# A change to a kernel

A Trainium2 kernel in raw Bass. Each change is traced through the code before it is run; then its result is given, and at the end why.

## The inputs

From the reference program:

~~~python
D_MODEL = 1024
BATCH = 1
SEQ = 512
DEPTH = 1
DEC_BATCH = 8
DEC_SEQ = 8
PAST_LEN = 2048
PAGE_SIZE = 128
N_HEADS = 8
HEAD_DIM = 64
N_KV_HEADS = 2
Q_PER_KV = N_HEADS // N_KV_HEADS
ATTN_WIDTH = N_HEADS * HEAD_DIM
CMP_BLOCK = 64
TOP_K_BLOCKS = 16
WINDOW = 512
WIN_QBLK = 128
SLC_QBLK = 32
FORCE_SCORE = 1.0e4
POOL_WIDTH = D_MODEL - ATTN_WIDTH
POOL_WINDOWS = (2, 4, 8, 16)
N_POOL_GROUPS = len(POOL_WINDOWS)
POOL_GROUP_WIDTH = POOL_WIDTH // N_POOL_GROUPS
POOL_BUF = max(POOL_WINDOWS) - 1
KV_COLS = 2 * N_KV_HEADS * HEAD_DIM
GATE_COLS = 3 * N_HEADS
IN_COLS = ATTN_WIDTH + 3 * KV_COLS + GATE_COLS + POOL_WIDTH
N_EXPERT_GROUPS = 4
EXPERTS_PER_GROUP = 4
N_EXPERTS = N_EXPERT_GROUPS * EXPERTS_PER_GROUP
D_EXPERT = 512
TOP_K_EXPERTS = 2
EPS = 1e-6
NEG = -1e30
kernel_name = 'hymba_nsa_pool_hmoe_step'
~~~

The reference program's inputs, by name, type and shape:

~~~text
x_prompt: float32 [1, 512, 1024]
x_sample: float32 [8, 8, 1024]
cache_cmp_kv: float32 [160, 128, 2, 2, 64]
cache_slc_kv: float32 [160, 128, 2, 2, 64]
state_win_kv: float32 [8, 512, 2, 2, 64]
state_pool: float32 [8, 15, 512]
page_table: int32 [8, 16]
norm1_g: float32 [1024]
w_in: float32 [1024, 1816]
q_norm_g: float32 [64]
k_norm_cmp_g: float32 [64]
k_norm_slc_g: float32 [64]
k_norm_win_g: float32 [64]
cmp_pos_emb: float32 [64, 64]
w_cmp_k: float32 [64, 64, 64]
w_cmp_v: float32 [64, 64, 64]
pool_w: float32 [4, 128, 128]
pool_scale: float32 [512]
w_out: float32 [1024, 1024]
norm2_g: float32 [1024]
w_router_group: float32 [1024, 4]
w_router_expert: float32 [1024, 16]
w_gate: float32 [16, 1024, 512]
w_up: float32 [16, 1024, 512]
w_down: float32 [16, 512, 1024]
~~~

## The kernel

This version passes the check below. Parts that the changes do not touch are left out, as marked.

~~~python
from contextlib import ExitStack
import concourse.bass as bass
import numpy as np
from concourse import mybir
F32 = mybir.dt.float32
I32 = mybir.dt.int32
ACT = mybir.ActivationFunctionType
ALU = mybir.AluOpType
X = mybir.AxisListType.X
P = 128
D = 1024
KC = D // P
SEQ, DB, DS, PAST = 512, 8, 8, 2048
NS = DB * DS
NT = SEQ + NS
TILES = 5
ROWS = [P, P, P, P, NS]
H, HD, KVH, G = 8, 64, 2, 4
# ... lines 19 to 22 left out
NBP = SEQ // 64
# ... lines 24 to 28 left out
NE, NG, EPG, DE = 16, 4, 4, 512
HALF = DE // 2
CAP = 640
MORE = CAP // P - 1
SEATS = 96
BERTH = P - SEATS
TRIO = SEATS // BERTH
NJ = NE // (TRIO + 1) * TRIO
FIRST = NE * SEATS
# ... lines 38 to 45 left out
FINAL = (0, 1, 2, 3)
# ... lines 47 to 52 left out
BESIDE = 2 * (SIDE - 1)
# ... lines 54 to 66 left out
def spread(ap, axis, n):
    shape = list(ap.shape)
    shape[axis] = n
    return ap.broadcast_to(shape)
# ... lines 71 to 97 left out
def place_loads():
    idle = [(0, i, s) for i, s in enumerate((2, 3, 4, 5, 1, 0, 6, 7))]
    placed, uses = {}, [0] * 8
    for n, (e, m, done) in enumerate(matrix_loads()):
        idle.sort()
        after, _, slot = idle.pop(0)
# ... lines 104 to 126 left out
DVE_MEAN, DVE_INVERSE, DVE_KEYS, DVE_TURN, DVE_PROMPT, DVE_LOGITS, DVE_PROBS, DVE_SCORE = 1, 2, 4, 4, 5, 7, 9, 11
DVE_PC, DVE_PC_MAX, DVE_PC_SLOPE, DVE_PC_SUM, DVE_PC_SHARE, DVE_MASK, DVE_VALUES, DVE_OWN = 11, 13, 14, 16, 17, 18, 21, 24
ACT_ROOT, ACT_EXP, ACT_PC_EXP, ACT_VALUES, ACT_TURNED = 1, 8, 15, 25, 26
def psum_plan():
    plan, used, nxt = {}, [0] * 8, [0]
    def add(name, bank=None, pool=8):
        if bank is None:
            bank = nxt[0] % pool
            nxt[0] = bank + 1
        plan[name] = (bank, used[bank])
        used[bank] += 1
# ... lines 138 to 146 left out
    for par in range(2):
        add(("cmp", 0, par), bank=6 + par)
# ... lines 149 to 152 left out
    for i in range(TILES):
        add(("qT", i), bank=(0, 2, 4)[i % 3])
        add(("kT", i), bank=(1, 3, 5)[i % 3])
    add("gate_rows", bank=4)
    nxt[0] = 0
    for u in range(AHEAD):
        for k in range(KVH):
            add(("p_s", u, k), bank=k)
    for u in range(NP + 3):
        if u + AHEAD < NP:
            for k in range(KVH):
                add(("p_s", u + AHEAD, k), bank=k)
        if u < NP:
            for k in range(KVH):
                add(("p_T", u, k), bank=2 + k)
        for at, names in ((PE_KEY_MEAN, [("key_norm", 5)]), (PE_LOGITS, [("cmp_s", 4)]), (PE_PC, [("pc_s", 5)]), (PE_SUM, [("cmp_sum", 4)]),
                          (PE_VALUES, [("vcT", 5)]), (PE_TURNED, [("pc_T", 4)])):
            if u == at:
                for name, b in names:
                    add(name, bank=b)
        for r, d in compress_steps(u):
            if r == 1 and d == 0:
                add(("cmp", 1, 0), bank=4)
                add(("cmp", 1, 1), bank=5)
        w = fourth_at(u, 6)
        if w is not None:
            add(("p_w", w), bank=6 + w % 2)
        w = fourth_at(u, 2)
        if w is not None:
            add(("p_o", w), bank=6 + w % 2)
# ... lines 183 to 218 left out
        for half in range(2):
# ... lines 220 to 240 left out
def hybrid_step(nc, a, out, scratch):
    with ExitStack() as ctx:
        def sb(name, shape, dt=F32):
            return ctx.enter_context(nc.sbuf_tensor(name, shape, dt))
        def sem(name):
            return ctx.enter_context(nc.semaphore(name))
        def sems(name, n):
            return [sem(f"{name}{i}") for i in range(n)]
        bank = [ctx.enter_context(nc.psum_tensor(f"bank{i}", [P, 512], F32)) for i in range(8)]
        EXPERT_BANKS = (bank[0], bank[1]), (bank[2], bank[3]), (bank[7], bank[3]), bank[4], (bank[5], bank[6])
        plan, used = psum_plan()
        full, free = sems("bank_full", 8), sems("bank_free", 8)
        def ps(name):
            return bank[plan[name][0]]
# ... lines 255 to 258 left out
        def filled(eng, name):
            b, n = plan[name]
            eng.wait_ge(full[b], n + 1)
        def taken(eng, name):
            b, n = plan[name]
            eng.wait_ge(free[b], n + 1)
# ... lines 265 to 268 left out
        def view(t, o, *shape):
            n = int(np.prod(shape))
            v = t[:, o:o + n]
            if len(shape) == 2:
                v = v.rearrange("p (a b) -> p a b", b=shape[1])
            if len(shape) == 3:
                v = v.rearrange("p (a b c) -> p a b c", b=shape[1], c=shape[2])
# ... lines 276 to 278 left out
        xh = sb("xh", [P, TILES, D])
        amT = sb("amT", [P, KC, NT])
        queries_bias = sb("queries_and_bias", [P, G * SEQ + PAST])
# ... lines 282 to 284 left out
        kTs = sb("kTs", [P, NT])
        kTw = sb("kTw", [P, NT])
        KCT = sb("KCT", [P, NBALL])
        VC = sb("VC", [P, 2, P])
# ... lines 289 to 305 left out
        qT = view(queries_bias, 0, G, SEQ)
        slc_bias = view(queries_bias, G * SEQ, PAST)
        xflat = xh[:, :, :].rearrange("p a b -> p (a b)")
        aflat = amT[:, 0:4, :].rearrange("p a b -> p (a b)")
        qflat = view(queries_bias, 0, G * SEQ)
# ... lines 311 to 319 left out
        dT = view(aflat, 512, NT)
        sel = view(aflat, 512 + NT, PAIRS, P)
# ... lines 322 to 335 left out
        def chunk_free(eng, r, d):
            n = r * (HD - 1) + d - RING
            if d < RING:
                if r:
                    for par in range(2):
                        filled(eng, ("cmp", 0, par))
            else:
                eng.wait_ge(chunk_used, n + 1)
# ... lines 344 to 421 left out
        nmax = sb("nmax", [1, 1], I32)
        seat_table = sb("seat_table", [P, 4])
        seat_idx = sb("seat_idx", [P, 2], I32)
        def expert_area(o, *shape):
            return view(arena, (SLC + o) % (6 * 4096), *shape)
# ... lines 427 to 438 left out
        ytok = [view(pflat, 5 * D + (TRIO + 2) * DE, D), view(queries, 0, D)]
# ... lines 440 to 445 left out
        same_token, token_diagonal, spot_of_sample = pflat[:, 8704:8704 + P], pflat[:, 8704 + P:8960], VC[:, 0, 0:NS]
        seat_rows, other_rows = (view(pflat, (2 + i) * D, D) for i in range(2))
# ... lines 448 to 467 left out
        st_res = sem("results_stored")
# ... lines 469 to 525 left out
        y_taken = sem("expert_rows_copied")
        st_y = sems("expert_rows_stored", 2)
        y_ld = sems("expert_rows_gathered", TILES)
        y_ready = sem("result_rows_ready")
# ... lines 530 to 540 left out
        o_p = sem("more_product_done")
        o_y = sem("more_rows_copied")
        o_st = sem("more_rows_stored")
        o_yl = sem("more_rows_gathered")
        o_add = sem("more_rows_added")
# ... lines 546 to 551 left out
        early_added = sem("gathered_rows_added")
        last_full = sem("last_shares_and_products_full")
        ld_seat = sem("seat_tables_and_rows_moved")
# ... lines 555 to 559 left out
            return k if half == 0 else HALF_PAGES + (k + 1) % HALF_PAGES
        def second_page(half, k):
            return HALF_PAGES + k if half == 0 else k
        def value_pages(b, half, k):
            first, second = first_page(half, k), second_page(half, k)
            head = page_values[b % 4][:, first * P:first * P + HD]
            return bass.AP(head.tensor, head.offset, [head.ap[0], ((second - first) * P + HD, KVH), (1, HD)])
        def key_buffer(t, j):
            return kb[(10 * t + j) % 8]
        def key_buffer_free(eng, t, j):
            n = 10 * t + j - 8
            if n >= 0:
                t0, j0 = n // 10, n % 10
                for name in [("win_s", t0)] if j0 >= 8 else [("slc_s", t0, j0 // 4, half) for half in range(2)]:
                    filled(eng, name)
# ... lines 575 to 582 stand in the diff
            def load_x(i, signal):
                src = a["x_prompt"][0, i * P:(i + 1) * P, :] if i < 4 else a["x_sample"].rearrange("b q d -> (b q) d")
                sp.dma_start(xh[0:ROWS[i], i, :], src).then_inc(signal, 16)
                if i == 4 and signal is ld_x[4]:
                    sp.dma_start(xh[NS:P, i, :], src).then_inc(signal, 16)
            load_x(0, ld_x[0])
            sp.dma_start(ident, a["c_mats"][:, 0, :]).then_inc(ld_c0, 16)
            def load_win(c, k0=0, k1=KC, signal=None):
                src = a["w_in"].rearrange("(k p) c -> p k c", p=P)[:, k0:k1, c * WC:(c + 1) * WC]
                sp.dma_start(w_in[c % 2][:, k0:k1, :], src).then_inc(signal or ld_win[c % 2], 16)
            load_win(0, 0, KC // 4, ld_half)
            load_win(0, KC // 4, KC // 2, ld_sel)
            load_x(1, ld_x[1])
            load_win(0, KC // 2, KC)
            for i in range(2, TILES):
# ... lines 598 to 601 left out
            for j, name in enumerate(("q_norm_g", "k_norm_slc_g", "k_norm_win_g")):
# ... lines 603 to 622 left out
            def load_cmp(b, kv):
                for k, number in enumerate(sp_pages[b]):
                    page = sp.snap(number, min_val=0, max_val=a["cache_cmp_kv"].shape[0] - 1)
                    src = a["cache_cmp_kv"][bass.ds(page, 1), :, kv:kv + 1, :, :].rearrange("a p c h d -> (a p) (c h d)")
# ... lines 627 to 650 left out
            def store(dst, src, signal=st_out):
                sp.dma_start(dst, src).then_inc(signal, 16)
# ... lines 653 to 678 left out
            def load_slc(b, first, count):
                for k, number in enumerate(sp_pages[b]):
                    page = sp.snap(number, min_val=0, max_val=a["cache_cmp_kv"].shape[0] - 1)
                    src = a["cache_slc_kv"][bass.ds(page, 1), :, first:first + count, :, :].rearrange("a p c h d -> (a p) c (h d)")
# ... lines 683 to 731 left out
                slot = placed[e, m][0]
                if m < 2:
                    dst = wslot[slot].rearrange("p (k f) -> p k f", k=KC)
                    src = (a["w_gate"], a["w_up"])[m][e].rearrange("(p k) f -> p k f", p=P)
                else:
                    dst = wslot[slot].rearrange("p (k f) -> p k f", k=DE // P)
                    src = a["w_down"][e].rearrange("(k p) f -> p k f", p=P)
                if after:
                    sp.wait_ge(product, after)
                sp.dma_start(dst, src).then_inc(ld_w[slot], 16)
            for n, (e, m, _) in enumerate(matrix_loads()):
                if n == 2:
                    sp.wait_ge(a_ready, PAIRS)
                if n == 5:
                    filled(sp, ("h", TILES - 1, 1))
# ... lines 747 to 752 stand in the diff
                with sp.Fori(0, NE) as e:
                    sp.wait_ge(o_p, e * MORE)
                    for j in range(3):
                        if j < 2:
                            dst = wslot[j].rearrange("p (k f) -> p k f", k=KC)
                            src = (a["w_gate"], a["w_up"])[j][bass.ds(e, 1), :, :].rearrange("a (p k) f -> p (a k) f", p=P)
                        else:
# ... lines 760 to 768 stand in the diff
            sp.wait_ge(st_out, 16 * (N_OUT + 1))
        @block.tensor
        def _(pe):
            pe.wait_ge(ld_c0, 16)
            def xT(i):
                n = ROWS[i]
                pe.wait_ge(ld_x[i], 16 if i < 4 else 32)
                for half in range(2):
                    opened(pe, ("xT", i, half))
                    for k in range(4):
                        c = (half * 4 + k) * P
                        last = pe.transpose(ps(("xT", i, half))[:, k * P:k * P + n], xh[0:n, i, c:c + P], ident[0:n, 0:n])
                    written(last, ("xT", i, half))
            xT(0)
            for c in range(4):
                for i in range(TILES):
                    n = ROWS[i]
                    if c == 0:
                        for half in range(2):
# ... lines 788 to 793 left out
                    for k in range(KC):
# ... lines 795 to 800 left out
                        for q in range(2 if i == 4 else 0):
                            last = pe.matmul(ps(("in", c, i))[NS * q:NS * q + NS, 0:WH], xnT[:, k, SEQ:NT],
# ... lines 803 to 807 left out
            def compress(r, d):
# ... lines 809 to 816 left out
                for par in range(2):
                    rows = slice(64 * par, 64 * par + 64)
                    for g in range(2):
                        last = pe.matmul(ps(("cmp", r, par))[64 * g:64 * g + 64, 0:2 * SIDE], w_cmp[r][rows, d, :],
                                         chunks[r][d % RING][rows, g, :], start=d == 0, stop=d == HD - 1)
# ... lines 822 to 831 left out
            for g in range(4):
# ... lines 833 to 850 left out
                written(pe.matmul(ps(("mix_p", g))[:, :], pool_w[:, g, :], dT[:, 0:SEQ], start=True, stop=True), ("mix_p", g))
                opened(pe, ("mix_s", g))
                written(pe.matmul(ps(("mix_s", g))[:, 0:NS], pool_w[:, g, :], dT[:, SEQ:NT], start=True, stop=True), ("mix_s", g))
            pe.wait_ge(q_ready, 1)
            pe.wait_ge(k_ready, 4 * TILES)
            for i in range(TILES):
# ... lines 857 to 862 left out
                for j, c in enumerate((CSLC, CWIN)):
# ... lines 864 to 873 left out
            def beside(u):
# ... lines 875 to 878 left out
                if u == PE_LOGITS:
# ... lines 880 to 882 left out
                    for t in range(PAIRS):
                        for s in range(2):
                            b = 2 * t + s
                            for h in range(KVH):
                                rows, q = slice(64 * h, 64 * h + 64), rows_of(s, h)
                                last = pe.matmul(ps("cmp_s")[q, t * NBS:(t + 1) * NBS], QS[rows, t, q], KCT[rows, b * NBS:(b + 1) * NBS],
# ... lines 889 to 934 left out
            def p_scores(u):
# ... lines 936 to 938 left out
                for k in range(KVH):
                    rows = slice(64 * k, 64 * k + 64)
                    opened(pe, ("p_s", u, k))
                    written(pe.matmul(ps(("p_s", u, k))[:, 0:n], qT[rows, g, i * P:(i + 1) * P], kt[rows, 0:n], start=True, stop=True),
# ... lines 943 to 988 left out
            def scores_of(t, name, keys_at, n):
                opened(pe, name)
                for s in range(2):
                    for h in range(KVH):
                        rows, q = slice(64 * h, 64 * h + 64), rows_of(s, h)
                        last = pe.matmul(ps(name)[q, 0:n], QS[rows, t, q], keys_at(s)[rows, :], start=True, stop=True)
                written(last, name)
            def s_scores(t):
# ... lines 997 to 1016 left out
                def scores(n):
# ... lines 1018 to 1023 left out
                    for s in range(2):
                        for h in range(KVH):
                            q = rows_of(s, h)
                            for half in range(2):
                                rows = slice(64 * half, 64 * half + 64)
                                last = pe.matmul(ps(names[half])[q, :], QS[rows, t, q], key_buffer(t, 4 * n + 2 * s + (h ^ half))[rows, :],
# ... lines 1030 to 1036 left out
                scores_of(t, ("new_s", t), lambda s: kTs[:, SEQ:NT], NS)
                scores_of(t, ("neww_s", t), lambda s: kTw[:, SEQ:NT], NS)
# ... lines 1039 to 1123 left out
            def projected_sample():
                for half in range(2):
                    opened(pe, ("h", 4, half))
                for k in range(KC):
                    for half in range(2):
                        last = pe.matmul(ps(("h", 4, half))[NS * half:NS * half + NS, :], amT[:, k, SEQ:NT],
# ... lines 1130 to 1139 left out
            def rows_T(i):
                n = ROWS[i]
                pe.wait_ge(h_ready, i + 1)
                for half in range(2):
                    opened(pe, ("nT", i, half))
                    for k in range(4):
                        c = (half * 4 + k) * P
                        last = pe.transpose(ps(("nT", i, half))[:, k * P:k * P + n], xh[0:n, i, c:c + P], ident[0:n, 0:n])
# ... lines 1148 to 1198 left out
            more = crowded(pe)
# ... lines 1200 to 1222 left out
            def both(j, m, dst, rows, c, start, stop):
                own, shared = (wslot[placed[e, m][0]][:, c] for e in experts_of(j))
                for q in range(TRIO + 1):
                    part = slice(BERTH * q, BERTH * (q + 1))
                    ins = pe.matmul(dst[part, :], rows[:, part], own if q < TRIO else shared, start=start, stop=stop)
# ... lines 1228 to 1258 left out
            def down_product(j, between):
                loaded(j, 2)
                pe.wait_ge(ht_taken, j + 1)
                for half in range(2):
                    if half:
                        between()
                    if j:
                        pe.wait_ge(y_taken, 2 * j - 1 + half)
# ... lines 1267 to 1270 left out
            pe.wait_ge(routed, routed_at("last_shares"))
            for n in range(2 * TILES):
                c = n % 2 * TILES + n // 2
                last = pe.matmul(BH[:, 0:2], picks[n], last_columns[:, :, c], start=n == 0, stop=n == 2 * TILES - 1)
            last.then_inc(last_full, 1)
            gathered_T(0)
            order = product_order()
            for n, (m, j) in enumerate(order):
                def between():
                    if (m, j) == (0, 0):
                        gathered_T(1)
                    if n == 2:
                        pe.wait_ge(last_ready, 2)
                        pe.matmul(BH[:, P:2 * P], ones, token_diagonal, start=True, stop=True).then_inc(last_full, 1)
                    if n + 1 < len(order) and order[n + 1][0] == 2 and order[n + 1][1] < NJ - 1:
                        hidden_T(order[n + 1][1])
# ... lines 1287 to 1293 stand in the diff
                        n = e * MORE + t
                        pe.wait_ge(o_xg, n * 16 + 16)
                        for k in range(KC):
                            ins = pe.transpose(BX[k // 4][:, k % 4 * P:(k % 4 + 1) * P], chunk_of(xg[0], k), ident)
                        ins.then_inc(o_x, 1)
                        pe.wait_ge(o_w, e * 48 + 48)
                        pe.wait_ge(o_xc, n * 2 + 2)
                        for j in range(2):
                            for k in range(KC):
                                ins = pe.matmul((BG[0], BU[0])[j][:, :], xgT[0][:, k, :], wslot[j][:, k * DE:(k + 1) * DE],
                                                start=k == 0, stop=k == KC - 1)
                        ins.then_inc(o_gu, 1)
                        pe.wait_ge(o_he, n + 1)
                        for k in range(DE // P):
                            ins = pe.transpose(BH[:, k * P:(k + 1) * P], sg[0][:, k * P:(k + 1) * P], ident)
                        ins.then_inc(o_ht, 1)
                        pe.wait_ge(o_hc, n + 1)
                        for half in range(2):
                            for k in range(DE // P):
                                c = k * D + half * 512
# ... lines 1314 to 1324 stand in the diff
                filled(sc, name)
                return sc.activation(dst, ps(name)[:, :].rearrange("p (k t) -> p k t", k=4)[:, :, 0:n], ACT.Copy)
            sc.dma_start(g1[:, :], a["norm1_g"].rearrange("(k p) -> p k", p=P), allow_slow_non_contiguous=True).then_inc(ld_g1, 16)
            sc.wait_ge(cleared, 2)
            for i in range(TILES):
                sc.wait_ge(ld_x[i], 16 if i < 4 else 32)
                if i:
                    sc.wait_ge(act_sq, i)
                sc.activation(view(pflat, 0, D), xh[:, i, :], ACT.Square, accum_out=st[:, i:i + 1]).then_inc(act_sq, 1)
            sc.wait_ge(ms_ready, 1)
            sc.activation(st[:, 16:21], st[:, 8:13], ACT.Sqrt).then_inc(rt_ready, 1)
            sc.wait_ge(ms_ready, 2)
            for c in range(4):
                for i in range(TILES):
                    n = ROWS[i]
# ... lines 1340 to 1359 left out
            for g in range(4):
# ... lines 1361 to 1363 left out
                read(sc.activation(dT[:, 0:SEQ], ps(("pool_p", g))[:, :], ACT.Copy), ("pool_p", g))
                filled(sc, ("mix_p", g))
                read(sc.activation(amT[:, 4 + g, 0:SEQ], ps(("mix_p", g))[:, :], ACT.Copy, scale=cols[:, 1 + g:2 + g]), ("mix_p", g))
# ... lines 1367 to 1472 left out
            for i in range(TILES):
                n = ROWS[i]
                if i == 4:
# ... lines 1476 to 1478 left out
                    sc.sem_inc(h_moved, 1)
# ... lines 1480 to 1482 left out
                sc.activation(proj[0:n, 0:2, CU:CU + 512], xh[0:n, i, :].rearrange("p (k c) -> p k c", k=2), ACT.Square,
# ... lines 1484 to 1489 left out
                sc.activation(normed(i)[0:n, :], xh[0:n, i, :], ACT.Copy, scale=rstd[0:n, 1, i:i + 1])\
# ... lines 1491 to 1502 left out
            def down_taken(j):
                if j >= 2:
                    sc.wait_ge(st_y[j % 2], j // 2 * 32)
                for half in range(2):
                    sc.wait_ge((down_half, product)[half], (j + 1, after(2, j))[half])
                    sc.activation(ytok[j % 2][:, half * 512:(half + 1) * 512], BY[half][:, :], ACT.Copy).then_inc(y_taken, 1)
                    if j + 1 < NJ:
                        c = slice(half * 512, (half + 1) * 512)
                        sc.wait_ge(y_taken, j * 2 + half + 1)
                        sc.dma_start(scratch["y"].rearrange("(r j) d -> r j d", j=NJ - 1)[0:P, j, c], ytok[j % 2][:, c])\
                            .then_inc(st_y[j % 2], 16)
            more = crowded(sc)
            for m, j in product_order():
                if (m, j) == (0, NJ - 1):
                    sc.wait_ge(ld_seat, 48)
                    sc.activation(seat_rows, seat_rows, ACT.Copy, scale=seat_table[:, 2:3]).then_inc(sg_ready, 1)
# ... lines 1519 to 1522 left out
            with sc.If(more):
                with sc.Fori(0, NE) as e:
                    with sc.Fori(0, MORE) as t:
                        n = e * MORE + t
# ... lines 1527 to 1532 left out
                        sc.wait_ge(o_p, n + 1)
# ... lines 1534 to 1537 left out
                        dst = scratch["more_y"].rearrange("(r e) d -> r e d", e=NE)[bass.ds(t * P, P), bass.ds(e, 1), :]
                        sc.dma_start(dst, more_rows.rearrange("p (a d) -> p a d", a=1)).then_inc(o_st, 16)
        @block.vector
        def _(ve):
            steps = [0]
            def link(ins):
                steps[0] += 1
                ins.then_inc(dve, 1)
                ve.wait_ge(dve, steps[0])
# ... lines 1547 to 1600 left out
            for g in range(4):
# ... lines 1602 to 1604 left out
                read(ve.tensor_copy(dT[:, SEQ:NT], ps(("pool_s", g))[:, 0:NS]), ("pool_s", g))
                filled(ve, ("mix_s", g))
                read(ve.tensor_scalar(amT[:, 4 + g, SEQ:NT], ps(("mix_s", g))[:, 0:NS], cols[:, 1 + g:2 + g], None, ALU.mult),
                     ("mix_s", g))
            def raw(r):
                for par in range(2):
# ... lines 1611 to 1613 left out
                    for g in range(2):
                        rows = slice(64 * g, 64 * g + 64)
                        last = ve.tensor_scalar((kcr, vcr)[r][64 * par:64 * par + 64, g * BESIDE:(g + 1) * BESIDE],
                                                ps(name)[rows, 0:BESIDE], posc[rows, par:par + 1], None, ALU.add)
# ... lines 1618 to 1626 left out
            ve.wait_ge(dve, steps[0])
# ... lines 1628 to 1632 left out
            def turned(src, dst, prompt_at, signal, halves=range(2)):
                s4 = src.rearrange("p (g n h) -> p g n h", g=2, h=2)
                pages_at = dst[:, 0:DB * NBS].rearrange("p (g n r) -> p g n r", g=2, r=2)
                for h in halves:
                    for par in range(2):
                        at, of = slice(64 * h, 64 * h + 64), slice(64 * par, 64 * par + 64)
                        ve.tensor_copy(pages_at[at, :, :, par], s4[of, :, 0:NPAGES // 2, h]).then_inc(signal, 1)
                        blocks = s4[of, :, NPAGES // 2:SIDE - 1, h].rearrange("p (a g) n -> p a g n", a=1)
                        to = prompt_at.rearrange("p (a g n r) -> p a g n r", g=2, n=2, r=2)[at, :, :, :, par]
                        ve.tensor_copy(to, spread(blocks, 1, to.shape[1])).then_inc(signal, 1)
            def queries_of_sample(part):
                taken(ve, ("qT", 4))
                for h, half in share([(h, half) for h in range(KVH) for half in range(2)], AHEAD, part):
# ... lines 1646 to 1651 left out
            def beside(u):
                if u == DVE_MEAN:
# ... lines 1654 to 1656 left out
                    ve.sem_inc(kc_ms, 1)
                if DVE_INVERSE <= u < DVE_INVERSE + 2:
                    ve.wait_ge(kc_rt, 1)
                    part = slice((u - DVE_INVERSE) * BESIDE, (u - DVE_INVERSE + 1) * BESIDE)
                    link(ve.reciprocal(ktmp[:, part], ktmp[:, part]))
# ... lines 1662 to 1723 left out
                if u == DVE_OWN:
                    filled(ve, "vcT")
                    rows = slice(0, H * NBP)
                    values = spread(ps("vcT")[rows, 2 * P:3 * P].rearrange("p (a k d) -> p a k d", a=1, k=KVH), 1, G)
                    own = spread(table["own"][rows].rearrange("p (g k a) -> p g k a", g=G, a=1), 3, HD)
                    ve.tensor_tensor(Vblk[rows, :].rearrange("p (g k d) -> p g k d", g=G, k=KVH), values, own, ALU.mult).then_inc(vb, 1)
# ... lines 1730 to 1736 left out
                if u == DVE_MASK + PAIRS + 2:
# ... lines 1738 to 1740 left out
                    for s in range(2):
                        for h, places in enumerate((((0, 0, half), (half, half + 2, half - 2), (NBS - 2, half, 2)), ((0, half, half), (half, 0, half)))):
# ... lines 1743 to 1749 left out
            def logits_of(u):
                i, g, b = pairs[u]
                n = (i + 1) * P
                for k in range(KVH):
# ... lines 1754 to 1757 left out
                    read(ve.tensor_tensor_reduce(pS[u % 4][:, k, 0:n], ps(("p_s", u, k))[:, 0:n], dist[:, SEQ - n:SEQ], -SLOPES[g + G * k], 3e38,
# ... lines 1759 to 1766 left out
            def share_of(w):
# ... lines 1768 to 1772 left out
                if b == 0:
                    read(ve.tensor_tensor(first, first, share, ALU.mult), ("p_w", w))
                    taken(ve, ("p_w", w))
                    ve.sem_inc(p_a, 1)
# ... lines 1777 to 1813 left out
            def result_of(p):
                filled(ve, ("a_T", p))
                for h in range(KVH):
                    q = slice(64 * h, 64 * h + 64)
                    o = amT[q, 0:4, SEQ + 16 * p:SEQ + 16 * p + 16].rearrange("p g (s q) -> p s g q", s=2)
# ... lines 1819 to 1822 left out
                ve.sem_inc(a_ready, 1)
# ... lines 1824 to 1827 left out
            for t in range(PAIRS + 1):
# ... lines 1829 to 1858 left out
                if t == 0:
                    for g in range(G):
                        filled(ve, ("pc_o", g))
                        read(ve.tensor_tensor(amT[:, g, 0:SEQ], ps(("pc_o", g))[:, :], amT[:, g, 0:SEQ], ALU.add), ("pc_o", g))
                        taken(ve, ("pc_o", g))
                        ve.sem_inc(p_a, 1)
# ... lines 1865 to 1913 left out
            def residual(i):
                n = ROWS[i]
                for half in range(2):
                    x = xh[0:n, i, half * 512:(half + 1) * 512]
# ... lines 1918 to 1924 left out
                ve.sem_inc(h_ready, 1)
# ... lines 1926 to 1983 left out
            ve.tensor_scalar(beyond, pos, float(SEATS), 8.0 * P, ALU.is_ge, ALU.mult)
            link(ve.scalar_tensor_tensor(row, in_fourth, float(SEATS), pos, ALU.mult, ALU.add))
# ... lines 1986 to 2000 left out
            link(ve.tensor_copy(nmax[:, :], r1[5][0:1, 0:1]))
            ve.sem_inc(routed, 1)
# ... lines 2003 to 2015 left out
            ve.sem_inc(routed, 1)
# ... lines 2017 to 2025 left out
            ve.sem_inc(routed, 1)
# ... lines 2027 to 2051 left out
            def last_seats():
                ve.wait_ge(last_full, 1)
# ... lines 2054 to 2056 left out
                link(ve.tensor_scalar(seat_idx[:, 0:1], last_shift, float(UNUSED), None, ALU.add))
                ve.tensor_scalar(spot_of_sample, table["row"][:, 0:NS], last_at, last_share, ALU.is_equal, ALU.mult).then_inc(last_ready, 1)
                ve.tensor_scalar(token_diagonal, ident, last_token, None, ALU.mult).then_inc(last_ready, 1)
            def seats_of_same_token():
                ve.wait_ge(last_full, 2)
                ve.tensor_scalar(same_token, BH[:, P:2 * P], last_token, last_share, ALU.is_equal, ALU.mult).then_inc(last_ready, 1)
            def seat_indices():
                ve.wait_ge(ld_seat, 32)
                ve.tensor_copy(seat_idx[:, 1:2], seat_table[:, 0:1]).then_inc(routed, 1)
            def gathered_rows(i):
                n = ROWS[i]
                ve.wait_ge(y_ld[i], 32)
                for k in range(2):
                    link(ve.scalar_tensor_tensor(xh[0:n, i, :], yb[i][k][0:n, :], gates1[0:n, k, i:i + 1], xh[0:n, i, :],
                                                 ALU.mult, ALU.add))
# ... lines 2072 to 2081 stand in the diff
            link(ve.scalar_tensor_tensor(slot_f, pos, float(NE), which, ALU.mult, ALU.add))
            link(ve.tensor_copy(slot_i[:, :, :], slot_f))
            link(ve.scalar_tensor_tensor(over_f, row, NJ - 1.0, job, ALU.mult, ALU.add))
            link(ve.tensor_tensor(over_f, over_f, is_last, ALU.subtract))
            link(ve.tensor_scalar(row_i[:, 0], over_f, EARLY - 1.0, None, ALU.min))
            link(ve.tensor_scalar(not_last, is_last, -1.0, 1.0, ALU.mult, ALU.add))
            other = by_token[:, :, 0]
            link(ve.tensor_tensor(other, over_f[:, 0], over_f[:, 1], ALU.subtract))
            link(ve.tensor_tensor(other, other, not_last[:, 0], ALU.mult))
            link(ve.tensor_tensor(other, other, over_f[:, 1], ALU.add))
            link(ve.tensor_scalar(other, other, EARLY - 1.0, None, ALU.min))
            ve.tensor_copy(by_token[:, :, 2], st[:, 16:16 + TILES])
            ve.memset(by_token[:, :, 3], 0.0)
            link(ve.tensor_scalar(over_f, slot_f, -float(FIRST), None, ALU.add))
            link(ve.tensor_scalar(row_i[:, 1], over_f, 0.0, None, ALU.max))
            link(ve.tensor_scalar(inside[:, :, :], over_f, 0.0, None, ALU.is_lt))
            link(ve.tensor_tensor(gates1[:, :, :], gates2[:, :, :], inside[:, :, :], ALU.mult))
            link(ve.tensor_tensor(gates2[:, :, :], gates2[:, :, :], gates1[:, :, :], ALU.subtract))
            link(ve.tensor_tensor(gates1[:, :, :], gates1[:, :, :], not_last, ALU.mult))
            link(ve.tensor_tensor(by_token[:, :, 1], gates1[:, 0, :], gates1[:, 1, :], ALU.add))
            ve.sem_inc(routed, 1)
# ... lines 2103 to 2109 stand in the diff
            for n, (m, j) in enumerate(order):
                if n + 1 < len(order) and order[n + 1][0] == 2:
                    if m == 1 and order[n + 1][1] == j:
                        gathered_rows(0)
                        hidden(j)
                        hidden_taken(j)
                        continue
                    hidden_taken(order[n + 1][1])
                if m == 1:
                    hidden(j)
                if n == 2:
                    seats_of_same_token()
                if m == 2 and j + TRIO < NJ:
# ... lines 2123 to 2141 stand in the diff
                        ve.wait_ge(o_x, n + 1)
                        ve.tensor_tensor(xgT[0][:, 4:8, :], BX[1][:, :].rearrange("p (k t) -> p k t", k=4), bc(g2_rows[:, 4:8], P), ALU.mult)\
                            .then_inc(o_xc, 1)
                        ve.wait_ge(o_gu, n + 1)
                        ve.wait_ge(o_sg, n + 1)
                        ve.tensor_tensor(sg[0], sg[0], BU[0][:, :], ALU.mult).then_inc(o_he, 1)
                        ve.wait_ge(o_ht, n + 1)
                        ve.tensor_copy(heT[0], BH[:, :].rearrange("p (k t) -> p k t", k=4)).then_inc(o_hc, 1)
                for i in range(TILES):
                    m = ROWS[i]
                    ve.wait_ge(o_yl, 32 * (i + 1))
                    for k in range(2):
# ... lines 2154 to 2168 stand in the diff
            def alone(ins, signal):
                n = counts[id(signal)] = counts.get(id(signal), 0) + 1
                ins.then_inc(signal, 1)
                po.wait_ge(signal, n)
            alone(po.memset(st[:, :], 0.0), cleared)
            alone(po.memset(proj[64:P, 4, :], 0.0), cleared)
            alone(po.memset(idx[:, :], 0), cleared)
            for j in range(5):
                po.dma_start(scratch["tokens"].rearrange("(p c) a -> p (c a)", p=P)[:, 16 * j:16 * j + 16], idx[:, 0:16])\
                    .then_inc(ld_zero, 16)
            po_pages, turns = {}, []
            def page_numbers(b):
                regs = [po.alloc_register(f"pool_page{b}_{k}_{len(turns)}") for k in range(PAGES)]
                turns.append(b)
                po.load(regs, a["page_table"][b:b + 1, :])
                po_pages[b] = regs
            def cmp_pages(b, kv):
                for k, number in enumerate(po_pages[b]):
                    page = po.snap(number, min_val=0, max_val=a["cache_cmp_kv"].shape[0] - 1)
                    src = a["cache_cmp_kv"][bass.ds(page, 1), :, kv:kv + 1, :, :].rearrange("a p c h d -> (a p) (c h d)")
                    po.dma_start(sides[:, b // 4, b % 4 * PAGES + k, :], src).then_inc(ld_last, 16)
            def slc_pages(b, first, count):
                for k, number in enumerate(po_pages[b]):
                    page = po.snap(number, min_val=0, max_val=a["cache_cmp_kv"].shape[0] - 1)
                    src = a["cache_slc_kv"][bass.ds(page, 1), :, first:first + count, :, :].rearrange("a p c h d -> (a p) c (h d)")
# ... lines 2194 to 2224 left out
            for j, c in enumerate((CSLC, CWIN)):
# ... lines 2226 to 2265 left out
            for j in range(BY_PE):
                po.indirect_dma_start(xg[j % 2], None, scratch["n2"], bass.IndirectOffsetOnAxis(idx[:, j:j + 1], 0))\
                    .then_inc(xg_ld[j % 2], 16)
            po.wait_ge(routed, routed_at("quads"))
            for j in range(BY_PE, NJ):
                if j == NJ // 2:
                    po.wait_ge(routed, routed_at("places"))
                    po.dma_start(scratch["by_token"].rearrange("(i p) c -> p i c", p=P), by_token).then_inc(ld_seat, 16)
                if j == NJ // 2 + 1:
                    po.wait_ge(ld_seat, 16)
                    po.indirect_dma_start(seat_table[:, :], None, scratch["by_token"], bass.IndirectOffsetOnAxis(idx[:, NJ - 1:NJ], 0))\
                        .then_inc(ld_seat, 16)
# ... lines 2278 to 2281 left out
                for q in range(QUADS):
                    po.indirect_dma_start(xg[j % 2][:, q * QD:(q + 1) * QD], None, scratch["n2"].rearrange("n (a c) -> (n a) c", a=QUADS),
                                          bass.IndirectOffsetOnAxis(idx_of_quads[:, q, j:j + 1], 0)).then_inc(xg_ld[j % 2], 16)
            po.wait_ge(product, after(1, NJ - 2))
            po.wait_ge(ld_seat, 32)
            po.indirect_dma_start(seat_rows, None, scratch["n2"], bass.IndirectOffsetOnAxis(idx[:, NJ - 1:NJ], 0)).then_inc(ld_seat, 16)
            po.wait_ge(routed, routed_at("seat_indices"))
            po.wait_ge(ld_seat, 48)
            po.wait_ge(st_y[0], 32 * (NJ // 2))
            po.wait_ge(st_y[1], 32 * (NJ // 2 - 1))
            po.wait_ge(product, after(2, NJ - 2))
            po.wait_ge(blocks_turned, QUADS * (NJ - BY_PE))
            for i in range(TILES):
                n = ROWS[i]
                for k in range(2):
                    po.indirect_dma_start(yb[i][k][0:n, :], None, scratch["y"], bass.IndirectOffsetOnAxis(row_i[0:n, 0, k, i:i + 1], 0))\
# ... lines 2298 to 2305 stand in the diff
                    n = ROWS[i]
                    for k in range(2):
                        po.indirect_dma_start(scratch["tokens"], bass.IndirectOffsetOnAxis(slot_i[0:n, k, i:i + 1], 0),
                                              tokid[0:n, i:i + 1], None).then_inc(scattered, 16)
                po.wait_ge(scattered, 16 * 2 * TILES)
                with po.Fori(0, NE) as e:
                    with po.Fori(0, MORE) as t:
                        n = e * MORE + t
                        po.wait_ge(o_x, n)
                        po.wait_ge(o_passed, n)
                        src = scratch["tokens"].rearrange("(r e) a -> r (e a)", e=NE)[bass.ds(t * P + SEATS, P), bass.ds(e, 1)]
                        po.dma_start(over_idx[:, :], src, allow_slow_non_contiguous=True).then_inc(o_idx, 16)
                        po.wait_ge(o_idx, n * 16 + 16)
                        po.tensor_tensor(passed[:, :], over_idx[0:1, :], over_idx[0:1, :], ALU.add).then_inc(o_passed, 1)
                        po.wait_ge(early_added, 1)
                        po.indirect_dma_start(xg[0], None, scratch["n2"], bass.IndirectOffsetOnAxis(over_idx[:, :], 0))\
                            .then_inc(o_xg, 16)
                po.wait_ge(o_p, NE * MORE)
                po.wait_ge(o_st, 16 * NE * MORE)
                for i in range(TILES):
                    m = ROWS[i]
                    if i:
                        po.wait_ge(o_add, 2 * i)
# ... lines 2329 to 2344 stand in the diff
            po.wait_ge(st_pool, 16 * (1 + DB))
N_C1 = 16 * (1 + 3 + 2 + 4 + 2 + 1 + 2)
N_OUT = 3 + 3 + DB
def tables():
    f = np.float32
    p, r = np.arange(P), np.arange(P)
    mats = np.zeros((P, 5, P), f)
    mats[:, 0] = np.eye(P)
    mats[:, 1] = 1
    mats[:, 2] = p[:, None] < p[None, :]
    seq, kvh, grp, q = r // 64, r // 32 % 2, r // 8 % 4, r % 8
    mats[:, 3] = (seq[:, None] == seq) & (kvh[:, None] == kvh) & (q[:, None] == q)
    mats[:, 4] = (p[:, None] // 64) == (p // 64)
    slope = np.array(SLOPES, f)[kvh * G + grp]
    small = {}
# ... lines 2360 to 2398 left out
    for g, w in enumerate(WINDOWS):
# ... lines 2400 to 2413 left out
    x = np.arange(SEQ)
# ... lines 2415 to 2426 left out
_OUTS = [("y_prompt", (1, SEQ, D)), ("y_sample", (DB, DS, D)),
         ("new_cmp_kv_prompt", (1, SEQ, 2, KVH, HD)), ("new_cmp_kv_sample", (DB, DS, 2, KVH, HD)),
         ("new_slc_kv_prompt", (1, SEQ, 2, KVH, HD)), ("new_slc_kv_sample", (DB, DS, 2, KVH, HD)),
         ("new_win_kv_prompt", (1, SEQ, 2, KVH, HD)), ("new_win_kv_sample", (DB, 512, 2, KVH, HD)),
         ("new_pool_prompt", (1, 15, 512)), ("new_pool_sample", (DB, 15, 512))]
def kernel(**inputs):
# ... lines 2433 to 2436 left out
    for name, value in [(n, inputs[n]) for n in _INS] + list(tables().items()):
        value = np.ascontiguousarray(value)
        arrays[f"in_{name}"] = value
        ins[name] = nc.dram_tensor(f"in_{name}", value.shape, mybir.dt.from_np(value.dtype), kind="ExternalInput").ap()
    for name, shape in _OUTS:
        outs[name] = nc.dram_tensor(f"out_{name}", shape, F32, kind="ExternalOutput").ap()
    scratch = {"n2": nc.dram_tensor("normed_rows", (NT, D), F32).ap(),
# ... lines 2444 to 2446 left out
               "more_y": nc.dram_tensor("more_expert_rows", (NE * MORE * P, D), F32).ap()}
# ... lines 2448 to 2450 left out
~~~

## The check

Each version is built for the chip and then run in the instruction-level simulator with its race detector on. The run must end, and the outputs must be finite and agree with the reference within bounds. A version can fail by a data race, a semaphore race, a deadlock, NaN or inf, wrong values, a read of memory that it has not written, or a refusal by the build. The simulator fills memory that was never written with NaN and refuses most reads of bytes that still belong to an earlier tile.

## Change 1, to the kernel above

~~~diff
--- before.py
+++ after.py
@@ -575,8 +575,6 @@
         def crowded(eng):
             eng.wait_ge(routed, routed_at("counts"))
             return eng.value_load(nmax[:, :], min_val=0, max_val=NT) > SEATS
-        def uncrowded(eng):
-            return eng.value_load(nmax[:, :], min_val=0, max_val=NT) < SEATS + 1
         block = ctx.enter_context(nc.Block())
         @block.sync
         def _(sp):
@@ -747,6 +745,9 @@
                 if n == 7:
                     sp.wait_ge(xg_ld[0], 16)
                 load_matrix(e, m, placed[e, m][2])
+            for i in range(TILES - 1):
+                sp.wait_ge(y_ready, i + 1)
+                sp.dma_start(out["y_prompt"][0, i * P:(i + 1) * P, :], xh[:, i, :]).then_inc(st_res, 16)
             with sp.If(crowded(sp)):
                 sp.wait_ge(product, after(2, NJ - 1))
                 sp.wait_ge(early_added, 1)
@@ -760,9 +761,10 @@
                             dst = wslot[j].rearrange("p (k f) -> p k f", k=DE // P)
                             src = a["w_down"][bass.ds(e, 1), :, :].rearrange("a (k p) f -> p (a k) f", p=P)
                         sp.dma_start(dst, src).then_inc(o_w, 16)
-            for i in range(TILES - 1):
-                sp.wait_ge(y_ready, i + 1)
-                sp.dma_start(out["y_prompt"][0, i * P:(i + 1) * P, :], xh[:, i, :]).then_inc(st_res, 16)
+                sp.wait_ge(o_add, 2 * TILES)
+                for i in range(TILES - 1):
+                    sp.dma_start(out["y_prompt"][0, i * P:(i + 1) * P, :], xh[:, i, :]).then_inc(st_res, 16)
+                sp.wait_ge(st_res, 2 * 16 * (TILES - 1))
             sp.wait_ge(y_ready, TILES + 3)
             sp.dma_start(out["y_sample"].rearrange("b q d -> (b q) d"), xh[0:NS, TILES - 1, :]).then_inc(st_out, 16)
             sp.wait_ge(st_res, 16 * (TILES - 1))
@@ -1287,7 +1289,14 @@
                 if (m, j) == (2, NJ - 1):
                     hidden_T(NJ - 1)
                 (gate_product, up_product, down_product)[m](j, between)
+            def last_rows(stationary, rows, b, signal):
+                for half in range(2):
+                    pe.wait_ge(y_taken, 2 * NJ - 1 + half)
+                    pe.matmul(bank[FINAL[b + half]][0:rows, :], stationary, ytok[(NJ - 1) % 2][:, half * 512:(half + 1) * 512],
+                              start=True, stop=True).then_inc(signal, 1)
+            last_rows(same_token, P, 0, last_full)
             with pe.If(more):
+                pe.wait_ge(y_ready, TILES + 1)
                 pe.wait_ge(y_taken, 2 * NJ)
                 with pe.Fori(0, NE) as e:
                     with pe.Fori(0, MORE) as t:
@@ -1314,11 +1323,8 @@
                                 ins = pe.matmul(BY[half][:, :], heT[0][:, k, :], wslot[2][:, c:c + 512], start=k == 0, stop=k == DE // P - 1)
                         ins.then_inc(o_p, 1)
                 pe.wait_ge(o_y, 2 * NE * MORE)
-            for n, (stationary, rows) in enumerate(((same_token, P), (spot_of_sample, NS))):
-                for half in range(2):
-                    pe.wait_ge(y_taken, 2 * NJ - 1 + half)
-                    pe.matmul(bank[FINAL[2 * n + half]][0:rows, :], stationary, ytok[(NJ - 1) % 2][:, half * 512:(half + 1) * 512],
-                              start=True, stop=True).then_inc(last_full, 1)
+                last_rows(same_token, P, 0, o_p)
+            last_rows(spot_of_sample, NS, 2, last_full)
         @block.scalar
         def _(sc):
             def copy4(name, dst, n):
@@ -2072,10 +2078,9 @@
             def other_row_added():
                 ve.wait_ge(ld_seat, 64)
                 link(ve.scalar_tensor_tensor(seat_rows, other_rows, seat_table[:, 1:2], seat_rows, ALU.mult, ALU.add))
-            def last_half_added(x, n, half):
+            def last_half_added(x, rows, half):
                 part = x[:, half * 512:(half + 1) * 512]
-                ve.wait_ge(last_full, 3 + 2 * n + half)
-                ve.tensor_tensor(part, bank[FINAL[2 * n + half]][0:part.shape[0], :], part, ALU.add).then_inc(y_ready, 1)
+                return ve.tensor_tensor(part, rows[:, :], part, ALU.add)
             gathered(0)
             link(ve.tensor_tensor(pair16, hot, over_k(wide("expert", NE)), ALU.mult))
             link(ve.tensor_reduce(which, pair16, X, ALU.add))
@@ -2103,7 +2108,7 @@
             link(ve.tensor_scalar(last_at, table["tile"][:, TILES - 1:TILES], -1.0, last_token, ALU.mult, ALU.add))
             last_seats()
             gathered(1)
-            more, calm = crowded(ve), uncrowded(ve)
+            more = crowded(ve)
             ve.wait_ge(xgt_ready, 2 * BY_PE)
             turned_rows(BY_PE)
             order = product_order()
@@ -2123,19 +2128,17 @@
                     turned_rows(j + TRIO)
                 if (m, j) == (2, NJ - 2 * TRIO):
                     seat_indices()
-            forked = steps[0]
-            with ve.If(calm):
+            ve.sem_inc(y_ready, 1)
+            for i in range(1, TILES - 1):
+                gathered_rows(i)
                 ve.sem_inc(y_ready, 1)
-                for i in range(1, TILES - 1):
-                    gathered_rows(i)
-                    ve.sem_inc(y_ready, 1)
-                other_row_added()
-            joined, steps[0] = steps[0], forked
+            other_row_added()
+            for half in range(2):
+                ve.wait_ge(last_full, 3 + half)
+                last_half_added(seat_rows, bank[FINAL[half]], half).then_inc(y_ready, 1)
+            gathered_rows(TILES - 1)
+            ve.sem_inc(early_added, 1)
             with ve.If(more):
-                for i in range(1, TILES):
-                    gathered_rows(i)
-                ve.sem_inc(dve, joined + 2 - steps[0])
-                ve.sem_inc(early_added, 1)
                 with ve.Fori(0, NE) as e:
                     with ve.Fori(0, MORE) as t:
                         n = e * MORE + t
@@ -2154,15 +2157,13 @@
                         ve.scalar_tensor_tensor(xh[0:m, i, :], over_yb[k][0:m, :], gates2[0:m, k, i:i + 1], xh[0:m, i, :],
                                                 ALU.mult, ALU.add).then_inc(o_add, 1)
                         ve.wait_ge(o_add, 2 * i + k + 1)
-                ve.sem_inc(y_ready, TILES - 1)
                 ve.wait_ge(o_yl, 32 * TILES + 16)
-            steps[0] = joined
+                for half in range(2):
+                    ve.wait_ge(o_p, NE * MORE + 1 + half)
+                    last_half_added(seat_rows, bank[FINAL[half]], half).then_inc(o_add, 1)
             for half in range(2):
-                last_half_added(seat_rows, 0, half)
-            with ve.If(calm):
-                gathered_rows(TILES - 1)
-            for half in range(2):
-                last_half_added(xh[0:NS, TILES - 1, :], 1, half)
+                ve.wait_ge(last_full, 5 + half)
+                last_half_added(xh[0:NS, TILES - 1, :], bank[FINAL[2 + half]][0:NS, :], half).then_inc(y_ready, 1)
         @block.gpsimd
         def _(po):
             counts = {}
@@ -2298,8 +2299,13 @@
                         .then_inc(y_ld[i], 16)
                 if i == TILES - 2:
                     po.indirect_dma_start(other_rows, None, scratch["y"], bass.IndirectOffsetOnAxis(seat_idx[:, 1:2], 0)).then_inc(ld_seat, 16)
-            more = crowded(po)
-            with po.If(more):
+            y_rows = out["y_prompt"].rearrange("b s d -> (b s) d")
+            at_rows = bass.IndirectOffsetOnAxis(seat_idx[:, 0:1], 0)
+            po.wait_ge(st_res, 16 * (TILES - 1))
+            po.wait_ge(y_ready, TILES + 1)
+            po.indirect_dma_start(y_rows, at_rows, seat_rows, None, bounds_check=SEQ - 1, oob_is_err=False).then_inc(ld_seat, 16)
+            po.wait_ge(ld_seat, 80)
+            with po.If(crowded(po)):
                 po.wait_ge(ld_zero, 16 * 5)
                 po.wait_ge(ld_c1, N_C1)
                 for i in range(TILES):
@@ -2329,16 +2335,11 @@
                     for k in range(2):
                         po.indirect_dma_start(over_yb[k][0:m, :], None, scratch["more_y"],
                                               bass.IndirectOffsetOnAxis(row_i[0:m, 1, k, i:i + 1], 0)).then_inc(o_yl, 16)
-            po.wait_ge(st_res, 16 * (TILES - 1))
-            y_rows = out["y_prompt"].rearrange("b s d -> (b s) d")
-            with po.If(more):
-                po.wait_ge(ld_seat, 64)
-                po.indirect_dma_start(seat_rows, None, y_rows, bass.IndirectOffsetOnAxis(seat_idx[:, 0:1], 0),
-                                      bounds_check=SEQ - 1, oob_is_err=False).then_inc(o_yl, 16)
-            po.wait_ge(y_ready, TILES + 1)
-            po.indirect_dma_start(y_rows, bass.IndirectOffsetOnAxis(seat_idx[:, 0:1], 0), seat_rows, None,
-                                  bounds_check=SEQ - 1, oob_is_err=False).then_inc(ld_seat, 16)
-            po.wait_ge(ld_seat, 80)
+                po.wait_ge(st_res, 2 * 16 * (TILES - 1))
+                po.indirect_dma_start(seat_rows, None, y_rows, at_rows, bounds_check=SEQ - 1, oob_is_err=False).then_inc(o_yl, 16)
+                po.wait_ge(o_add, 2 * TILES + 2)
+                po.indirect_dma_start(y_rows, at_rows, seat_rows, None, bounds_check=SEQ - 1, oob_is_err=False).then_inc(ld_seat, 16)
+                po.wait_ge(ld_seat, 96)
             for s in st_win:
                 po.wait_ge(s, 64)
             po.wait_ge(st_out, 16 * N_OUT)
~~~

### Trace

1. The diff, in order.
   - `uncrowded` is deleted.
   - SP: the four `y_prompt` stores (`st_res`) move before the crowded branch, and a second set of four is added inside it.
   - PE: `last_rows` writes banks FINAL = 0,1 before the branch with `last_full`. The branch gains a `y_ready` wait, and repeats banks 0,1 with `o_p` after the loop. Banks 2,3 come last.
   - DVE: `last_half_added` takes a bank and returns its instruction. `calm` is gone, so the gathered additions, `other_row_added`, the seat halves and `early_added` are unconditional. The branch adds two seat halves on `o_add`.
   - Pool: the scatter of `seat_rows` precedes the branch. Inside, the gather on `o_yl` is kept and a second scatter (`ld_seat`) is added.

2. `y_ready` by hand, with TILES = 5. DVE increments after tile 0 (1), after tiles 1, 2, 3 (2, 3, 4), at the seat halves (5, 6) and at the sample halves (7, 8). SP waits 1..4 for the stores and `TILES + 3` = 8 for the sample. PE and Pool wait `TILES + 1` = 6. One engine makes all the increments, in program order. Each of the first four follows a `link`, which waits for its addition. Every wait value names one increment.

3. `last_full`: 1 and 2 earlier, then 3, 4 from `last_rows(same_token, P, 0, last_full)`, and 5, 6 from the sample call. DVE waits 1, 2, `3 + half` and `5 + half`. PE makes all six in order, so the numbers agree.

4. Does PE read `same_token` or `ytok[1]` too early now? Each matmul has `pe.wait_ge(y_taken, 2 * NJ - 1 + half)`, i.e. 23 and 24, which ScalarE raises after copying the last product halves. `seats_of_same_token()` sits at DVE's n == 2, long before `hidden_taken(NJ - 1)`, and `down_product` waits `ht_taken` for the last job. The write of `same_token` is therefore behind PE's matmul.

5. Banks 0,1 in the crowded path. The names are bound in a line left out, but the order of `EXPERT_BANKS` with `BG` first fits 0,1. PE writes them, DVE reads them in `last_half_added` raising `y_ready` to 6, and the loop's first transpose stands behind `pe.wait_ge(y_ready, TILES + 1)`. After n = 63, the second `last_rows` overwrites them. PE has passed `o_xc` >= 128, so DVE's reads of BX are over, and `o_y` 128 as well. Banks 2,3 are written afterwards. The gate result was consumed before `o_he` 64, which PE waited on. No bank has two engines at once.

6. `o_p`: 64 increments from the loop, then 65 and 66. SP waits at most 60, ScalarE at most 64, Pool 64, DVE `NE * MORE + 1 + half` = 65 and 66. PE's matmuls complete in program order, as the Trainium skill's TensorE page states, so 64 cannot be met by a later product.

7. `ld_seat`: table store 16, seat table 32, seat rows 48, other row 64, first scatter 80, second scatter 96. DVE's wait of 64 in `other_row_added` comes before `y_ready` 5, and the first scatter needs `y_ready` 6, so the increment to 80 cannot feed it. Pool waits 80 before the branch and 96 inside. Two transfers are not in flight across these last values.

8. Can Pool hang by waiting ahead of the branch? It needs `st_res` 64 and `y_ready` 6. SP's stores need only `y_ready` 4. DVE needs the `y_ld` gathers and `ld_seat` 64, already issued by Pool, and `last_full` 4, which PE reaches before its branch. None of them needs the loop. In the loop, SP's weights wait on `early_added`, now raised by DVE after tile 4, and PE waits `o_xg` from Pool after its scatter. The chain has no cycle in either direction of the branch.

9. First stores against the additions in the branch. SP reads `xh` by DMA, and DVE later writes it with `o_add`. Pool passed `st_res` >= 64 before entering, and DVE's additions wait on `o_yl`, fed by Pool's gathers afterwards. The reads have landed. A further point: the first scatter writes `y_prompt` rows which SP's second stores overwrite. SP waits `o_add` 10, reached through `o_yl`, which Pool issues only after `ld_seat` 80. Write after write is ordered.

10. `st_res` second round: 64 + 64 = 128 = `2 * 16 * (TILES - 1)`. Pool's gather from `y_rows` waits 128, so all four stores have landed, as the Trainium skill's DMA page requires for reading what another DMA wrote. The increments beyond 64 come only after Pool's 64 wait was passed. SP's final wait of 64 is redundant in that path and exact in the calm one.

11. `o_yl` in the branch: ten gathers give 160, the seat gather 176 = `32 * TILES + 16`. `o_add` is 10 after the tiles, then 11 and 12. Pool waits 12 before the second scatter. The gather overwrites `seat_rows` after the first scatter's completion (80) and DVE's first writes (6), and DVE adds after 176. Everything on that buffer alternates through completed waits.

12. Values. In the calm path `seat_rows` gets the other row and then the last product, as before. In the crowded path the second store carries `xh` with tiles 0..3 complete except the last-seat share. The gather takes those rows, and the share is added again from a fresh product of `same_token` and `ytok[1]`, so nothing is counted twice. Out-of-bounds rows keep old data and are not scattered. The removed code also needed `same_token` and `ytok[1]` to survive the loop, and no printed line of the loop writes either.

13. The step counter: the fork bookkeeping on `dve` is gone. The links before the branch are straight-line and the branch's printed lines use none, so `steps[0]` equals the semaphore on both paths. The RAW from `other_row_added` to the seat halves has a `link` wait. The RAW on tile 4 of `xh` is behind either the links of `gathered_rows` or `o_add` 10.

14. Operands: `rows[:, :]` works on a bank or on its `[0:NS, :]` slice. Each addition has one PSUM input, legal for DVE. Matmul outputs are 512 fp32, one bank. Part of the loop body and the placement of `over_yb` and `more_rows` are left out. Either of these over `seat_rows` would still be behind `ld_seat` 80, through `o_xg`.

15. Forecast: no fault is found. The riskiest access is the repeated store, gather and scatter of `y_prompt` rows, closed by `po.wait_ge(st_res, 2 * 16 * (TILES - 1))` and `po.wait_ge(ld_seat, 80)`. PE's reuse of banks 0,1 is closed by `pe.wait_ge(y_ready, TILES + 1)`. The version is expected to pass.

Verdict before the run: it passes the check (chance of passing: 88 in 100).

### Result

The version passed the check. It also gave the right result on a Trainium2 chip.

## Why change 1 passed

A near version deadlocked:

~~~text
DeadlockException: Deadlock detected!
simulate(): machine quiescent with 5 timeline(s) still parked — deadlock:
  The program has branches, so an instruction said to be still to come may never run.
  Core 0: SP is stuck at I-2114 (EventSemaphore, just after kernel.py:769): results_stored (Sem149) is 64 and must be >= 80. SP I-2104 (DMACopy, kernel.py:766) would have added 16, but SP has gone past it and it hasn't run.
  Core 0: PL is stuck at I-11036 (EventSemaphore): barrier_Pool_Activation_PE_DVE_SP_gather (Sem96) is 3 and must be >= 4. SP I-11033 (Drain, just after kernel.py:769) would add 1, but comes 2 instructions after I-2114, where SP is stuck.
[cut]
~~~

From that version to this one:

~~~diff
--- before.py
+++ after.py
@@ -768,5 +768,5 @@
             sp.wait_ge(y_ready, TILES + 3)
             sp.dma_start(out["y_sample"].rearrange("b q d -> (b q) d"), xh[0:NS, TILES - 1, :]).then_inc(st_out, 16)
-            sp.wait_ge(st_res, 16 * TILES)
+            sp.wait_ge(st_res, 16 * (TILES - 1))
             sp.wait_ge(st_out, 16 * (N_OUT + 1))
         @block.tensor
~~~

The easiest break is in the counts of `st_res`, because the stores to `y_prompt` now stand in two places. Four run always, before `with sp.If(crowded(sp)):`, and four more only inside it. When the branch is not taken, the total is 16 × 4 = 64, and SP's last wait on it is `sp.wait_ge(st_res, 16 * (TILES - 1))`, which asks for exactly 64.

The near version asked for `16 * TILES` = 80. Its message says `results_stored` is 64 and must be at least 80. The DMA I-2104, which would have added 16, was passed over without running, and by the line numbers of the diff kernel.py:766 is the store inside the branch, which was not taken. SP never reached its drain, and the end barrier stayed at 3 of 4. The rule comes from code and message: a wait after a branch may ask for no more than every path delivers in total.

In the taken branch the total is 128. There SP and Pool each wait for `2 * 16 * (TILES - 1)`, so the last wait is already met. Those second stores cannot feed Pool's earlier wait for 64: SP issues them after `sp.wait_ge(o_add, 2 * TILES)`, which needs Pool inside its own branch. The message shows the untaken path; whether the passing run entered the branch is not printed.

The trace in hindsight. The forecast was right. Step 10 decided it: 64 on the untaken path is "exact in the calm one", which is the count the near version missed, and 128 in the branch. Step 8 supports it, since Pool's waits before the branch need nothing from the loop. The last sentence of step 4 states its order the wrong way round: by that step's own waits the write of `same_token` comes before PE's matmul, and the matmul is behind it. Step 5 took the order of the banks from names bound in a left-out line. Steps 12 and 13 leaned on "printed" lines, and the loop is partly left out. The pass and the chip result settle the untaken path's counts. The reasoning for the crowded branch in steps 5, 6, 9, 11 and 12 is not confirmed by any message, and for that branch it is not known to have been run.

To carry over. When stores are split into a set that always runs and a set inside a branch, total the semaphore for each path, and check that every wait after the branch asks for no more than the path without it delivers.
